# A change to a kernel

A Trainium2 kernel in raw Bass. Each change is traced through the code before it is run; then its result is given, and at the end why.

## The inputs

From the reference program:

~~~python
D_MODEL = 1024
BATCH = 1
SEQ = 1024
DEPTH = 1
CTX_LEN = 256
GRID_W = 64
N_MOD = 6
EPS = 1e-6
GLA_HEADS = 4
GLA_DK = 64
GLA_DV = 128
GLA_LR = 16
GLA_TAU = 16.0
GLA_CHUNK = 64
ML_HEADS = 4
ML_DH = 128
ML_CHUNK = 64
CONV_K = 3
N_GROUPS = 4
EXP_PER_GROUP = 8
N_EXPERTS = N_GROUPS * EXP_PER_GROUP
TOP_K = 2
D_EXPERT = 512
MOE_BLOCK = 128
GLA_QK_W = GLA_HEADS * GLA_DK
GLA_V_W = GLA_HEADS * GLA_DV
ML_W = ML_HEADS * ML_DH
MIX_W = GLA_V_W + ML_W
IN_SPLITS = (GLA_QK_W, GLA_QK_W, GLA_V_W, GLA_V_W, 2 * GLA_LR, 2 * ML_W, ML_W, ML_W, 2 * ML_HEADS, 2 * ML_HEADS)
IN_W = sum(IN_SPLITS)
MIX_WIDTH = 512
N_BRANCH = 4
MLA_HEADS = 8
QK_NOPE = 64
QK_ROPE = 32
V_HEAD = 64
Q_LORA = 384
KV_LORA = 256
ROPE_THETA = 10000.0
Q_BLOCK = 128
POOL_WINDOWS = (2, 4, 8, 16)
POOL_GROUP = MIX_WIDTH // 4
SSD_HEADS = 8
SSD_HEADDIM = 64
SSD_GROUPS = 2
SSD_STATE = 64
SSD_CHUNK = 128
CONV_WIDTH = 4
SSD_XBC = SSD_HEADS * SSD_HEADDIM + 2 * SSD_GROUPS * SSD_STATE
LRU_BLOCKS = 8
def setup_inputs(seed=0):
    out = dict(first_inputs(seed))
    for name, value in second_inputs(seed + 1).items():
        if name != "x":
            out[name + "_2"] = value
    return out
def setup_inputs(seed=0):
    import zlib
    import numpy as np
    out = dict(_drawn_inputs(seed))
    spreads = {}
    factors = {'ml_conv_b': 8.0,
     'ml_i_b': 8.0,
     'ml_norm_g': 3.014,
     'router_group_b': 3.49,
     'router_expert_b': 4.253,
     'q_norm_2': 8.0,
     'kv_norm_2': 8.0,
     'ssd_conv_b_2': 48.168,
     'ssd_d_2': 39.336,
     'lru_conv_b_2': 12.986,
     'lru_b_a_2': 200.0,
     'lru_b_i_2': 64.0,
     'g_ple_2': 200.0,
     'pool_scale_2': 5.961,
     'ssd_dt_bias_2': 64.0,
     'ssd_a_log_2': 8.0,
     'ssd_norm_2': 8.0,
     'lru_w_a_2': 2.925,
     'g_mlp_2': 3.628}
    for name, (base, spread) in spreads.items():
        noise = np.random.default_rng([zlib.crc32(name.encode()), seed]).standard_normal(out[name].shape)
        drawn = base * np.exp(spread * noise) if base else spread * noise
        out[name] = __import__('jax').numpy.asarray(drawn.astype(out[name].dtype))
    for name, factor in factors.items():
        out[name] = (out[name] * factor).astype(out[name].dtype)
    return out
~~~

## The kernel

This version passes the check below. Parts that the changes do not touch are left out, as marked.

~~~python
import math
from contextlib import ExitStack
import numpy as np
import concourse.bass as bass
from concourse import mybir
F32 = mybir.dt.float32
I32 = mybir.dt.int32
F32R = mybir.dt.float32r
U32 = mybir.dt.uint32
ALU = mybir.AluOpType
ACT = mybir.ActivationFunctionType
AX = mybir.AxisListType
P = 128
# ... lines 14 to 18 left out
CH = 128
# ... lines 20 to 23 left out
BANK = 512
# ... lines 25 to 41 left out
    def sem(self, name):
        self.used.append(self.nc.alloc_semaphore(f"{self.name}_{name}"))
        return self.used[-1]
# ... lines 45 to 47 left out
    def __init__(self, eng, sem, n=0):
        self.eng, self.sem, self.n = eng, sem, n
# ... lines 50 to 108 left out
def gemm(nc, name, w, kt, nt, rhs, total, evac, evac_on="scalar", out_dram=None, side_dram=None):
    cs = chunks_of(total)
    nb = len(cs)
    with Stage(nc, name) as s:
        W = Weights(nc, s, w, kt * P, nt)
        ob = [s.sb(f"o{j}", [P, total]) for j in range(2)] if out_dram is not None else None
        xb = [s.sb(f"x{j}", [P, total]) for j in range(2)] if side_dram is not None else None
        ps = [[s.ps(f"p{j}_{c}") for c in range(nb)] for j in range(2)]
        summed, out_taken, stored, x_in = s.sems("summed", 2), s.sems("taken", 2), s.sems("stored", 2), s.sems("x_in", 2)
# ... lines 118 to 169 left out
def gemm_tokens(nc, name, w, groups, width, h, hl, t0, nt, out_dram, beside=None):
# ... lines 171 to 173 left out
    with Stage(nc, name) as s:
# ... lines 175 to 179 left out
        w_in, summed, taken, stored = s.sems("w_in", 2), s.sem("summed"), s.sem("taken"), s.sems("stored", 4)
        rounded, parted = s.sem("rounded"), s.sem("parted")
        cut = [slice(x * half, (x + 1) * half) for x in range(2)]
# ... lines 183 to 239 left out
def gemm_small(nc, name, w, kt, nt, rhs, total, evac, evac_on="scalar", out_dram=None, side=None, side_dram=None, unroll=2):
    cs = chunks_of(total)
    nb = len(cs)
    with Stage(nc, name) as s:
        wb = [s.sb(f"w{j}", [P, kt * P]) for j in range(unroll)]
        ob = [s.sb(f"o{j}", [P, total]) for j in range(unroll)] if out_dram is not None else None
        xb = [s.sb(f"x{j}", [P, total]) for j in range(unroll)] if side_dram is not None else None
        ps = [[s.ps(f"p{j}_{c}") for c in range(nb)] for j in range(unroll)]
        w_in, summed, out_taken = s.sems("w_in", unroll), s.sems("summed", unroll), s.sems("taken", unroll)
# ... lines 249 to 298 left out
def norm_channels(nc, name, src, total, dst, gain, shift, ones, width=D):
    kt = width // P
    cs = chunks_of(total)
    with Stage(nc, name) as s:
# ... lines 303 to 305 left out
        squared, used, summed = s.sem("squared"), s.sem("used"), s.sem("summed")
        meant, rooted, scaled, own = s.sem("meant"), s.sem("rooted"), s.sem("scaled"), s.sem("own")
        with nc.Block() as block:
            @block.scalar
            def _(act):
                n = 0
                for a, m in cs:
                    for k in range(kt):
                        if n >= 2:
                            act.wait_ge(used, n - 1)
                        nc.scalar.activation(sq[n % 2][:, 0:m], src[:, k, a:a + m], ACT.Square).then_inc(squared, 1)
# ... lines 317 to 334 left out
            def _(dve):
# ... lines 336 to 342 left out
                for k in range(kt):
                    nc.vector.tensor_tensor(dst[:, k, 0:total], src[:, k, 0:total], rs[:], ALU.mult).then_inc(scaled, 1)
def norm_split(nc, name, src, total, high, rest, gain, shift, ones):
    cs = chunks_of(total)
    with Stage(nc, name) as s:
# ... lines 348 to 353 left out
        with nc.Block() as block:
            @block.scalar
            def _(act):
                n = 0
                for a, m in cs:
                    for k in range(KD):
                        if n >= 2:
                            act.wait_ge(used, n - 1)
                        nc.scalar.activation(sq[n % 2][:, 0:m], src[:, k, a:a + m], ACT.Square).then_inc(squared, 1)
# ... lines 363 to 381 left out
            def _(dve):
# ... lines 383 to 389 left out
                for k in range(KD + 1):
                    if k < KD:
                        if k >= 2:
                            dve.wait_ge(gained, 2 * (k - 1))
                        nc.vector.tensor_tensor(t[k % 2][:], src[:, k, 0:total], rs[:], ALU.mult).then_inc(scaled, 1)
# ... lines 395 to 407 left out
        turned, own = s.sem("turned"), s.sem("own")
# ... lines 409 to 455 left out
            own = z.sem("own")
# ... lines 457 to 475 left out
class GridConv:
# ... lines 477 to 485 left out
        self.summed, self.gated, self.done, self.stored, self.own = (
            s.sems("summed", 2), s.sems("gated", 2), s.sems("done", 2), s.sems("stored", 2), s.sem("own"))
        self.steps = 0
    def load(self, sp, n):
        j = n % 2
        if n == 0:
            for dst, src in ((self.w, "conv_w"), (self.b, "conv_b"), (self.post, "conv_post")):
                sp.dma_start(dst[:], self.A[src]).then_inc(self.consts, 16)
# ... lines 494 to 502 left out
        V, j, rows = self.nc.vector, n % 2, self.ROWS
# ... lines 504 to 532 left out
def gla_gates(nc, A, R, qk, fac, room, room2):
    cs = chunks_of(TOT)
    with Stage(nc, "gg") as s:
# ... lines 536 to 544 left out
        got, summed, exped, own, zeroed = s.sem("got"), s.sem("summed"), s.sem("exped"), s.sem("own"), s.sem("zeroed")
        per = len(cs) + 13
        with nc.Block() as block:
            @block.sync
            def _(sp):
                for dst, src in ((lr[:], R["z_cm"][12]), (up[:], A["gla_up_w"]), (upb[:], A["gla_up_b"]),
# ... lines 551 to 553 left out
                    sp.dma_start(dst, src).then_inc(got, 16)
# ... lines 555 to 571 left out
            def _(dve):
                dve.wait_ge(got, 96)
                st = Steps(dve, own)
                for n in range(4):
# ... lines 576 to 580 left out
                    dve.wait_ge(exped, 5 * n + 2)
# ... lines 582 to 594 left out
                    dve.wait_ge(exped, 5 * n + 5)
# ... lines 596 to 605 left out
            def _(act):
                for n in range(4):
                    start = per * n
                    act.wait_ge(own, start + len(cs) + 1)
                    nc.scalar.activation(u[:], u[:], ACT.Exp).then_inc(exped, 1)
                    act.wait_ge(exped, 5 * n + 1)
                    nc.scalar.activation(u[:], u[:], ACT.Ln, bias=1.0).then_inc(exped, 1)
                    act.wait_ge(own, start + len(cs) + 8)
                    nc.scalar.activation(e[:], u[:], ACT.Exp).then_inc(exped, 1)
                    act.wait_ge(exped, 5 * n + 3)
                    nc.scalar.activation(u[:], u[:], ACT.Exp, scale=-1.0).then_inc(exped, 1)
                    nc.scalar.activation(f[:], f[:], ACT.Exp).then_inc(exped, 1)
def gla_scan(nc, A, R, qk, fac, v, out, C):
    with Stage(nc, "gs") as s:
# ... lines 620 to 626 left out
        cut, att_done, kt_done, masked, kt_taken, mid_done, o_done, stepped, o_taken, own = (
            s.sem(x) for x in ("cut", "att_done", "kt_done", "masked", "kt_taken", "mid_done", "o_done", "stepped", "o_taken", "own"))
# ... lines 629 to 634 left out
        with nc.Block() as block:
            @block.vector
            def _(dve):
# ... lines 638 to 641 left out
                def emit(n, c, i):
                    st = Steps(dve, own, n * n_own + 2)
                    dve.wait_ge(stepped, n)
                    for d in range(2):
                        ins = nc.vector.tensor_copy(cur[:, d], qk[:, d, bass.ds(c[d], 1)].rearrange("p a t q c -> p (a t) q c"))
                        ins.then_inc(cut, 1)
                    if i is not None:
                        nc.vector.tensor_tensor(mid[:], state[:], factor(n, 0).broadcast_to([P, 4, GLA_DV]), ALU.mult).then_inc(mid_done, 1)
                        dve.wait_ge(att_done, i + 1)
                        nc.vector.memset(seen[:], 0.0)
                        for d in range(2):
                            nc.vector.copy_predicated(att[:, d], C["keep"][:, d].unsqueeze(1).broadcast_to([P, GLA_H, CH]),
                                                      pa[:, d].rearrange("p (h t) -> p h t", t=CH)).then_inc(masked, 1)
# ... lines 655 to 665 left out
            def _(pe):
                def emit(n, c, i):
                    pe.wait_ge(cut, n * 2 + 2)
# ... lines 669 to 677 left out
                    if i is not None:
                        pe.wait_ge(masked, i * 2 + 2)
# ... lines 680 to 694 left out
            def _(act):
                def emit(n, c, i):
                    act.wait_ge(kt_done, n + 1)
                    act.wait_ge(stepped, n)
                    nc.scalar.activation(kt[:], pk[:], ACT.Copy).then_inc(kt_taken, 1)
                    if i is not None:
                        act.wait_ge(o_done, i + 1)
                        for d in range(2):
                            nc.scalar.activation(out[:, d, bass.ds(c[d] - NCC, 1), :], po[d][:], ACT.Copy).then_inc(o_taken, 1)
                steps(emit, act)
def mlstm_gates(nc, A, R, negm, cols, C):
    R64 = 64
    with Stage(nc, "mg") as s:
# ... lines 708 to 710 left out
        zeroed, got, exped, rows, turned, own = (s.sem(x) for x in ("zeroed", "got", "exped", "rows", "turned", "own"))
        with nc.Block() as block:
# ... lines 713 to 722 left out
            def _(dve):
# ... lines 724 to 731 left out
                dve.wait_ge(exped, 2)
# ... lines 733 to 755 left out
            def _(act):
                act.wait_ge(own, 3)
                nc.scalar.activation(t[:], t[:], ACT.Exp).then_inc(exped, 1)
                act.wait_ge(exped, 1)
                nc.scalar.activation(t[:], t[:], ACT.Ln, bias=1.0).then_inc(exped, 1)
                act.wait_ge(own, 18)
                nc.scalar.activation(cols[:, 1], cols[:, 1], ACT.Exp).then_inc(exped, 1)
# ... lines 763 to 772 left out
def mlstm_scan(nc, A, R, negm, cols, v, out, C):
    H = ML_H
    heads = lambda x: x.rearrange("p (h t) -> p h t", h=H)
    wide = lambda x: x.unsqueeze(2).broadcast_to([P, H, CH])
# ... lines 777 to 796 left out
    with Stage(nc, "ms") as s:
# ... lines 798 to 800 left out
        got, start = s.sem("got"), s.sem("start")
        with nc.Block() as block:
# ... lines 803 to 808 left out
            def _(act):
                act.wait_ge(got, 48)
                def cut(w, n, c, i):
                    act.wait_ge(w.stepped, n)
                    nc.scalar.activation(w.kcur[:], k[:, :, bass.ds(c * CH, CH)], ACT.Copy).then_inc(w.k_cut, 1)
# ... lines 814 to 821 left out
            def _(dve):
# ... lines 823 to 843 left out
                        st.then(V.tensor_tensor(w.arg[:], w.arg[:], C["cut"][:, w.d].unsqueeze(1).broadcast_to([P, H, CH]), ALU.min))
                    V.tensor_scalar(w.mbefore[:], mend, -1.0, None, ALU.mult).then_inc(w.args, 1)
                def weigh(w, n, c, i):
                    e = n if i is None else i * 3 + NCC
                    if i is not None:
# ... lines 849 to 852 left out
                        V.tensor_tensor(w.pt[:], w.arg[:], heads(w.pq[:]), ALU.mult).then_inc(w.weighed, 1)
                    dve.wait_ge(w.exps, e + (1 if i is None else 3))
                    dve.wait_ge(w.kt_done, n + 1)
                    V.tensor_tensor(w.kw[:], heads(w.pk[:]), wide(w.kd[:, 0]), ALU.mult).then_inc(w.kw_done, 1)
# ... lines 857 to 915 left out
def mixer_norm(nc, A, R, out, mixT, C):
    H = 8
# ... lines 918 to 924 left out
        got, rooted, meant, sig_done, sig_used, y_done, turned, moved, own = (
            s.sem(x) for x in ("got", "rooted", "meant", "sig_done", "sig_used", "y_done", "turned", "moved", "own"))
# ... lines 927 to 982 left out
def router_logits(nc, A, R, h, L, C):
    with Stage(nc, "rl") as s:
# ... lines 985 to 987 left out
        got, logits, biased, turned, moved, stored = s.sem("got"), s.sem("logits"), s.sem("biased"), s.sem("turned"), s.sem("moved"), s.sems("stored", 2)
        with nc.Block() as block:
            @block.sync
            def _(sp):
                sp.dma_start(w[:], A["router_w"]).then_inc(got, 16)
                sp.dma_start(b[:], A["router_b"].broadcast_to([P, NG + NE])).then_inc(got, 16)
# ... lines 994 to 1019 left out
            def _(act):
                for c in range(NCX):
# ... lines 1022 to 1024 left out
                    for x in range(2):
                        nc.scalar.activation(row[c % 2][:, x * BANK:(x + 1) * BANK], pt[c % 2][x][:], ACT.Copy).then_inc(moved, 1)
def route(nc, A, R, L, dest, wt, owner, pairs, C):
    G2 = [P, NCX, NG, EG]
    with Stage(nc, "rt") as s:
# ... lines 1030 to 1034 left out
        before = s.sb("before", [P, NE])
# ... lines 1036 to 1039 left out
        got, hots, counted, exps, placed, filled, noted, scattered, own = (
            s.sem(x) for x in ("got", "hots", "counted", "exps", "placed", "filled", "noted", "scattered", "own"))
        with nc.Block() as block:
            @block.sync
            def _(sp):
                sp.dma_start(ids[:], A["expert_ids"].broadcast_to([P, NE])).then_inc(got, 16)
                sp.dma_start(bids[:], A["block_ids"].broadcast_to([P, NBLK + 2])).then_inc(got, 16)
# ... lines 1047 to 1138 left out
def experts(nc, A, R, owner, pairs, C):
    with Stage(nc, "ex") as s:
# ... lines 1141 to 1146 left out
        px, ph, py = ([s.ps(f"{n}{j}") for j in range(2)] for n in ("px", "ph", "py"))
# ... lines 1148 to 1155 left out
        with nc.Block() as block:
# ... lines 1157 to 1159 left out
            def _(sp):
# ... lines 1161 to 1169 left out
                sp.dma_start(R["yrows"][NE * SLOT:NBLK * SLOT, :].rearrange("(b p) n -> p b n", p=P),
                             y[:].unsqueeze(1).broadcast_to([P, NBLK - NE, D])).then_inc(cleared, 16)
# ... lines 1172 to 1194 left out
            def _(pe):
# ... lines 1196 to 1208 left out
                with pe.Fori(0, n) as i:
                    for j in range(2):
# ... lines 1211 to 1223 left out
                        for g in range(2):
                            cut = slice(g * BANK, (g + 1) * BANK)
# ... lines 1226 to 1229 left out
            def _(act):
                S = nc.scalar
                def high(m, dst, cs=range(4)):
                    for c in cs:
                        act.wait_ge(raw_in[c], m * 16 + 16)
                        S.activation(chunk(dst, c), raw[c][:], ACT.Copy).then_inc(rounded, 1)
                def rows_high(b):
                    for g in range(2):
                        act.wait_ge(turned, b * 2 + g + 1)
                        S.activation(xh[:, 4 * g:4 * g + 4, :], turn(px[g]), ACT.Copy).then_inc(xh_done, 1)
# ... lines 1240 to 1243 left out
                with act.Fori(0, n) as i:
                    for j in range(2):
# ... lines 1246 to 1252 left out
                        S.activation(hh[:], turn(pt), ACT.Copy).then_inc(hh_done, 1)
# ... lines 1254 to 1258 left out
                        S.activation(y[:, 0:BANK], py[0][:], ACT.Copy).then_inc(taken, 1)
# ... lines 1260 to 1262 left out
            def _(dve):
                V = nc.vector
                def rest(m, dst, dst_high, cs=range(4)):
                    for c in cs:
                        dve.wait_ge(rounded, m * 4 + c + 1)
                        V.tensor_tensor(chunk(dst, c), raw[c][:], chunk(dst_high, c).bitcast(F32), ALU.subtract).then_inc(left, 1)
# ... lines 1269 to 1300 left out
        got, mixed, turned, added, own = s.sems("got", 2), s.sem("mixed"), s.sem("turned"), s.sem("added"), s.sem("own")
# ... lines 1302 to 1332 left out
def first_block(nc, A, R, C):
    with Stage(nc, "b1") as s:
# ... lines 1335 to 1358 left out
        with Stage(nc, "moe") as m:
            dest, wt, owner, pairs = m.sb("dest", [P, NCX, 2], I32), m.sb("wt", [P, NCX, 2]), m.sb("owner", [P, NBLK + 2], I32), m.sb("pairs", [P, 1], I32)
            with Stage(nc, "route") as q:
                x, h, gain = q.sb("x", [P, KD, SEQ]), q.sb("h", [P, KD, SEQ]), q.sb("gain", [P, 2, KD])
                L = q.sb("L", [P, NCX, NG + NE])
                own = q.sem("own")
# ... lines 1365 to 1388 left out
def rope_tables(nc, A, cosf, sinf):
    with Stage(nc, "rope") as s:
        pos, inv = s.sb("pos", [P, SEQ], I32), s.sb("inv", [P, 1])
        got, angled, own = s.sem("got"), s.sem("angled"), s.sem("own")
        with nc.Block() as block:
            @block.sync
            def _(sp):
                sp.dma_start(pos[:], A["positions"].broadcast_to([P, SEQ])).then_inc(got, 16)
# ... lines 1397 to 1422 left out
        swapped, taken, own = s.sem("swapped"), s.sem("taken"), s.sem("own")
# ... lines 1424 to 1441 left out
def attention(nc, q, k, v, o, C):
    QB = SEQ // P
    SCALE = (NOPE + ROPE) ** -0.5
    with Stage(nc, "at") as s:
# ... lines 1446 to 1451 left out
        cut, scored, maxed, exped, turned, moved, summed, taken, own = (
            s.sem(x) for x in ("cut", "scored", "maxed", "exped", "turned", "moved", "summed", "taken", "own"))
        NT = sum(-(-(b + 1) // 4) for b in range(QB))
        before = [sum(-(-(x + 1) // 4) for x in range(b)) for b in range(QB)]
        with nc.Block() as block:
            @block.scalar
            def _(act):
                with act.Fori(0, MH // 2) as i:
                    for j in range(2):
                        hd = i * 2 + j
                        act.wait_ge(summed, hd * QB)
                        nc.scalar.activation(qc[j][:], q[:, bass.ds(hd, 1), :].rearrange("p a t -> p (a t)"), ACT.Copy).then_inc(cut, 1)
                        for b in range(QB):
                            n, w = hd * QB + b, (b + 1) * P
                            act.wait_ge(maxed, n + 1)
                            nc.scalar.activation(pr[b % 2][:, 0:w], S[b % 2][:, 0:w], ACT.Exp, bias=mx[b % 2][:, 1:2], scale=SCALE,
                                                 accum_out=sm[b % 2][:, 0:1]).then_inc(exped, 1)
                            act.wait_ge(exped, n + 1)
                            for g in range(-(-(b + 1) // 4)):
                                m = min(4, b + 1 - 4 * g)
                                act.wait_ge(turned, hd * NT + before[b] + g + 1)
                                nc.scalar.activation(pT[b % 2][:, g * BANK:g * BANK + m * P], T[(before[b] + g) % 2][:, 0:m * P], ACT.Copy).then_inc(moved, 1)
            @block.vector
            def _(dve):
                V = nc.vector
                with dve.Fori(0, MH // 2) as i:
                    for j in range(2):
                        hd = i * 2 + j
                        st = Steps(dve, own, hd * (3 * QB))
                        def greatest(b):
                            n, w = hd * QB + b, (b + 1) * P
                            dve.wait_ge(scored, n + 1)
                            st.then(V.tensor_tensor(S[b % 2][:, w - P:w], S[b % 2][:, w - P:w], C["cutq"][:], ALU.add))
                            st.then(V.reduce_max(mx[b % 2][:, 0:1], S[b % 2][:, 0:w], AX.X))
                            V.tensor_scalar(mx[b % 2][:, 1:2], mx[b % 2][:, 0:1], -SCALE, None, ALU.mult).then_inc(maxed, 1)
                        greatest(0)
                        for b in range(QB):
                            if b + 1 < QB:
                                greatest(b + 1)
                            dve.wait_ge(exped, hd * QB + b + 1)
                            st.then(V.reciprocal(sm[b % 2][:, 1:2], sm[b % 2][:, 0:1]))
                            dve.wait_ge(summed, hd * QB + b + 1)
                            V.tensor_scalar(o[:, b, bass.ds(hd * VH, VH)], O[b % 2][:, 0:VH], sm[b % 2][:, 1:2], None, ALU.mult).then_inc(taken, 1)
            @block.tensor
            def _(pe):
                with pe.Fori(0, MH // 2) as i:
                    for j in range(2):
                        hd = i * 2 + j
                        pe.wait_ge(cut, hd + 1)
                        def score(b):
                            w = (b + 1) * P
                            for a, m in chunks_of(w):
                                mm = nc.tensor.matmul(S[b % 2][:, a:a + m], qc[j][:, b * P:(b + 1) * P], k[:, bass.ds(hd, 1), a:a + m], start=True, stop=True)
# ... lines 1505 to 1514 stand in the diff
                                    pe.wait_ge(moved, hd * NT + before[b] + g - 1)
# ... lines 1516 to 1521 stand in the diff
                            for x in range(b + 1):
                                mm = nc.tensor.matmul(O[b % 2][:, 0:VH], pT[b % 2][:, x * P:(x + 1) * P], v[:, x, bass.ds(hd * VH, VH)], start=(x == 0), stop=(x == b))
                            mm.then_inc(summed, 1)
def to_channels(nc, name, o, nt, nk, dst, gain, C):
    with Stage(nc, name) as s:
        cur, out = s.sb("cur", [P, nk * P]), s.sb("out", [P, nk, nt * P])
        g = s.sb("g", [P, nk])
        ps = s.ps("ps")
        cut, turned, moved, got = s.sem("cut"), s.sem("turned"), s.sem("moved"), s.sem("got")
        with nc.Block() as block:
            @block.vector
            def _(dve):
                with dve.Fori(0, nt) as i:
                    dve.wait_ge(turned, i)
                    nc.vector.tensor_copy(cur[:], o[:, bass.ds(i, 1), :].rearrange("p a n -> p (a n)")).then_inc(cut, 1)
            @block.tensor
            def _(pe):
                with pe.Fori(0, nt) as i:
                    pe.wait_ge(cut, i + 1)
# ... lines 1541 to 1545 left out
            def _(act):
# ... lines 1547 to 1549 left out
                with act.Fori(0, nt) as i:
                    act.wait_ge(turned, i + 1)
                    for k in range(nk):
                        nc.scalar.activation(out[:, k, bass.ds(i * P, P)], ps[:, k * P:(k + 1) * P], ACT.Copy,
                                             scale=1.0 if gain is None else g[:, k:k + 1]).then_inc(moved, 1)
                act.wait_ge(moved, nt * nk)
                act.dma_start(dst.rearrange("k p t -> p k t"), out[:]).then_inc(got, 16)
                act.wait_ge(got, 16 if gain is None else 32)
def mla(nc, A, R, C):
    with Stage(nc, "mla") as s:
        q, k, v = s.sb("q", [P, MH, SEQ]), s.sb("k", [P, MH, SEQ]), s.sb("v", [P, SEQ // P, MH * VH])
        with Stage(nc, "mlp") as m:
# ... lines 1562 to 1570 left out
            gemm_small(nc, "uq", A["w_uq"], 3, MH, lambda n, a, w: cq[:, n, a:a + w], SEQ,
                 lambda ns, out, ps, n, a, w, side: nc.scalar.activation(q[:, bass.ds(n, 1), a:a + w], ps.unsqueeze(1), ACT.Copy))
            rotate(nc, "rotq", q, MH, cosf, sinf, swap)
            rotate(nc, "rotk", kr, 1, cosf, sinf, swap)
            gemm_small(nc, "uk", A["w_uk"], 2, MH, lambda n, a, w: ckv[:, n, a:a + w], SEQ,
                 lambda ns, out, ps, n, a, w, side: nc.vector.tensor_tensor(k[:, bass.ds(n, 1), a:a + w], ps.unsqueeze(1), kr[:, :, a:a + w], ALU.add), evac_on="vector")
            with Stage(nc, "uv") as u:
                ps = [u.ps(f"p{c}") for c in range(SEQ // P)]
                summed, moved = u.sem("summed"), u.sem("moved")
                with nc.Block() as block:
# ... lines 1581 to 1587 left out
                    def _(act):
                        for c in range(SEQ // P):
                            act.wait_ge(summed, c + 1)
                            nc.scalar.activation(v[:, c, :], ps[c][:], ACT.Copy).then_inc(moved, 1)
# ... lines 1592 to 1594 left out
def pool_mixer(nc, A, R, C):
    PAD = 16
    with Stage(nc, "po") as s:
# ... lines 1598 to 1602 left out
        got, pooled, summed, own, moved = s.sem("got"), s.sem("pooled"), s.sem("summed"), s.sem("own"), s.sem("moved")
        with nc.Block() as block:
            @block.sync
            def _(sp):
                for a, b in ((u[:], R["u"][U_POOL:U_POOL + 4].rearrange("n p t -> p n t")), (inv[:], A["pool_inv"].rearrange("(o g) t -> o g t", o=1).broadcast_to([P, 4, SEQ])),
# ... lines 1608 to 1613 left out
            def _(dve):
# ... lines 1615 to 1618 left out
                for g in range(4):
                    st.then(V.tensor_copy(buf[0][:, PAD:], u[:, g, :]))
                    src = 0
                    for j in range(g + 1):
                        dst = 1 + j % 2
                        st.then(V.tensor_tensor(buf[dst][:, PAD:], buf[src][:, PAD:], buf[src][:, PAD - 2 ** j:PAD - 2 ** j + SEQ], ALU.add))
                        src = dst
                    st.then(V.tensor_tensor(d[:, g, :], buf[src][:, PAD:], inv[:, g, :], ALU.mult))
# ... lines 1627 to 1634 left out
            def _(act):
                act.wait_ge(got, 64)
                for n in range(8):
                    act.wait_ge(summed, n + 1)
                    nc.scalar.activation(y[:, n // 2, n % 2 * BANK:(n % 2 + 1) * BANK], ps[n][:], ACT.Copy, scale=sc[:, n // 2:n // 2 + 1]).then_inc(moved, 1)
# ... lines 1640 to 1643 left out
def rglru(nc, A, R, C):
    with Stage(nc, "lr") as s:
# ... lines 1646 to 1651 left out
        got, x_in, convd, summed, gated, ready, own, stored, done, act_own, gelued = (
            s.sem("got"), s.sems("x_in", 2), *(s.sem(n) for n in ("convd", "summed", "gated", "ready", "own", "stored", "done", "act_own", "gelued")))
        with nc.Block() as block:
# ... lines 1655 to 1664 left out
            def _(dve):
# ... lines 1666 to 1674 left out
                for n in range(4):
# ... lines 1676 to 1679 left out
                    V.tensor_scalar(r[:], r[:], lam[:, n:n + 1], None, ALU.mult).then_inc(ready, 1)
# ... lines 1681 to 1684 left out
                    V.tensor_copy(it[:], t[:]).then_inc(ready, 1)
# ... lines 1686 to 1698 left out
            def _(act):
# ... lines 1700 to 1705 left out
                for n in range(4):
                    for c in range(4):
                        act.wait_ge(summed, 4 * n + c + 1)
                        dst, b = (r, ba) if c < 2 else (it, bi)
                        S.activation(dst[:, c % 2 * BANK:(c % 2 + 1) * BANK], ps[c][:], ACT.Sigmoid, bias=b[:, n:n + 1]).then_inc(gated, 1)
                    act.wait_ge(ready, 2 * n + 1)
# ... lines 1712 to 1715 left out
                    act.wait_ge(ready, 2 * n + 2)
# ... lines 1717 to 1720 left out
SH, SHD, SDN = 8, 64, 64
NCK = SEQ // P
def ssd_conv(nc, A, R, xt, bt, bch, cz, C):
    with Stage(nc, "sc") as s:
# ... lines 1725 to 1728 left out
        got, x_in, own, convd, silu, cut, turned, moved, padded = (s.sem("got"), s.sems("x_in", 2), *(s.sem(n) for n in (
            "own", "convd", "silu", "cut", "turned", "moved", "padded")))
        with nc.Block() as block:
# ... lines 1732 to 1740 left out
            def _(dve):
# ... lines 1742 to 1744 left out
                st.then(V.memset(cz[:], 0.0))
# ... lines 1746 to 1750 left out
                with dve.Fori(0, NCK) as i:
                    dve.wait_ge(silu, 6)
                    dve.wait_ge(turned, i)
                    V.tensor_copy(cur[:], xo[:, 0:5, bass.ds(i * P, P)]).then_inc(cut, 1)
                V.tensor_copy(bch[:], xo[:, 4, :]).then_inc(padded, 1)
                for g in range(2):
                    V.tensor_copy(cz[g * 64:g * 64 + 64, g, :], xo[g * 64:g * 64 + 64, 5, :]).then_inc(padded, 1)
                dve.wait_ge(padded, 3)
            @block.scalar
            def _(act):
# ... lines 1761 to 1764 left out
                with act.Fori(0, NCK) as i:
                    act.wait_ge(turned, i + 1)
                    nc.scalar.activation(xt[:, bass.ds(i, 1), :], ps[:, 0:BANK].unsqueeze(1), ACT.Copy).then_inc(moved, 1)
                    nc.scalar.activation(bt[:, bass.ds(i, 1), :], ps[:, BANK:BANK + P].unsqueeze(1), ACT.Copy).then_inc(moved, 1)
            @block.tensor
            def _(pe):
                with pe.Fori(0, NCK) as i:
                    pe.wait_ge(cut, i + 1)
# ... lines 1773 to 1776 left out
def ssd_decays(nc, A, R, dt, a, acs, tot, eacs, back, incl, C):
    with Stage(nc, "sa") as s:
        al, bi, u = s.sb("al", [P, SH]), s.sb("bi", [P, SH]), s.sb("u", [P, NCK, SH])
        dtr = s.sb("dtr", [SH, SEQ])
        ps, pt, pd = s.ps("ps"), s.ps("pt"), s.ps("pd")
        turned = s.sem("turned")
        got, own, ready, exped, summed = (s.sem(n) for n in ("got", "own", "ready", "exped", "summed"))
        with nc.Block() as block:
            @block.sync
            def _(sp):
                sp.dma_start(dtr[:], R["u"][U_KR, NOPE + ROPE:NOPE + ROPE + SH, :]).then_inc(got, 16)
                sp.dma_start(al[:], A["ssd_a_log"].broadcast_to([P, SH])).then_inc(got, 16)
                sp.dma_start(bi[:], A["ssd_dt_bias"].broadcast_to([P, SH])).then_inc(got, 16)
            @block.vector
            def _(dve):
                V, st = nc.vector, Steps(dve, own)
                over = lambda x: x[:].unsqueeze(1).broadcast_to([P, NCK, SH])
# ... lines 1794 to 1796 left out
                st.then(V.tensor_tensor(dt[:], pd[:, 0:NCK * SH].rearrange("p (c h) -> p c h", h=SH), over(bi), ALU.add))
                V.scalar_tensor_tensor(u[:], dt[:], -1.0, dt[:], ALU.mult, ALU.min).then_inc(ready, 1)
                dve.wait_ge(exped, 3)
                st.then(V.scalar_tensor_tensor(dt[:], dt[:], 0.0, u[:], ALU.max, ALU.add))
                st.then(V.scalar_tensor_tensor(a[:], dt[:], -1.0, over(al), ALU.mult, ALU.mult))
                V.tensor_copy(al[:], al[:]).then_inc(ready, 1)
                dve.wait_ge(summed, 2)
                flat = lambda x: x[:].rearrange("p c h -> p (c h)")
                st.then(V.tensor_copy(flat(acs), ps[:, 0:NCK * SH]))
                st.then(V.tensor_copy(flat(tot), pt[:, 0:NCK * SH]))
                V.tensor_tensor(back[:], tot[:], acs[:], ALU.subtract).then_inc(ready, 1)
            @block.tensor
            def _(pe):
                pe.wait_ge(got, 48)
                for c in range(NCK):
                    mm = nc.tensor.transpose(pd[:, c * SH:(c + 1) * SH], dtr[:, c * P:(c + 1) * P], C["ident"][0:SH, 0:SH])
                mm.then_inc(turned, 1)
                pe.wait_ge(ready, 2)
                nc.tensor.matmul(ps[:, 0:NCK * SH], incl[:], a[:].rearrange("p c h -> p (c h)"), start=True, stop=True).then_inc(summed, 1)
                nc.tensor.matmul(pt[:, 0:NCK * SH], C["ones"][:], a[:].rearrange("p c h -> p (c h)"), start=True, stop=True).then_inc(summed, 1)
            @block.scalar
            def _(act):
                S = nc.scalar
                act.wait_ge(got, 48)
                S.activation(al[:], al[:], ACT.Exp).then_inc(exped, 1)
                act.wait_ge(ready, 1)
                S.activation(u[:], u[:], ACT.Exp).then_inc(exped, 1)
                act.wait_ge(exped, 2)
                S.activation(u[:], u[:], ACT.Ln, bias=1.0).then_inc(exped, 1)
                act.wait_ge(ready, 3)
                S.activation(eacs[:], acs[:], ACT.Exp).then_inc(exped, 1)
                S.activation(back[:], back[:], ACT.Exp).then_inc(exped, 1)
                S.activation(tot[:], tot[:], ACT.Exp).then_inc(exped, 1)
def ssd(nc, A, R, C):
    with Stage(nc, "sd") as s:
        xt, y = s.sb("xt", [P, NCK, SH * SHD]), s.sb("y", [P, NCK, SH * SHD])
        bt, bch, cz = s.sb("bt", [P, NCK, P]), s.sb("bch", [P, SEQ]), s.sb("cz", [P, 2, SEQ])
        dt, a, acs, tot, eacs, back = (s.sb(n, [P, NCK, SH]) for n in ("dt", "a", "acs", "tot", "eacs", "back"))
        incl = s.sb("incl", [P, P])
        ssd_conv(nc, A, R, xt, bt, bch, cz, C)
        ssd_decays(nc, A, R, dt, a, acs, tot, eacs, back, incl, C)
        with Stage(nc, "ss") as q:
            abc, L, M = q.sb("abc", [P, SH, P]), q.sb("L", [P, SH, P]), q.sb("M", [P, SH, P])
            bc, btc, cc = q.sb("bc", [P, P]), q.sb("btc", [P, P]), q.sb("cc", [P, 2, P])
# ... lines 1841 to 1848 stand in the diff
                @block.sync
                def _(sp):
                    sp.dma_start(d8[:], A["ssd_d"].broadcast_to([P, SH])).then_inc(got, 16)
                @block.vector
                def _(dve):
                    V = nc.vector
                    dve.wait_ge(got, 16)
                    V.tensor_copy(heads(dsk[:]), d8[:].unsqueeze(2).broadcast_to([P, SH, SHD])).then_inc(own, 1)
                    V.memset(S[:], 0.0).then_inc(own, 1)
                    dve.wait_ge(own, 2)
                    with dve.Fori(0, NCK) as i:
                        st = Steps(dve, own, i * 8 + 2)
# ... lines 1861 to 1872 stand in the diff
                        st.then(V.tensor_tensor(t[:], at(xt).rearrange("p a n -> p (a n)"), dsk[:], ALU.mult))
                        dve.wait_ge(exped, i + 1)
                        dve.wait_ge(rowed, i * 2 + 2)
                        for g in range(2):
                            V.tensor_tensor(M[:, 4 * g:4 * g + 4, :], L[:, 4 * g:4 * g + 4, :],
                                            cb[:, g * P:(g + 1) * P].unsqueeze(1).broadcast_to([P, 4, P]), ALU.mult).then_inc(masked, 1)
                        dve.wait_ge(summed, i * 3 + 1)
                        st.then(V.tensor_tensor(heads(y_i), heads(yo[:]), wide(at(eacs)), ALU.mult))
                        st.then(V.tensor_tensor(y_i, y_i, t[:], ALU.add))
                        st.then(V.tensor_tensor(heads(S[:]), heads(S[:]), wide(at(tot)), ALU.mult))
                        dve.wait_ge(summed, i * 3 + 2)
                        st.then(V.tensor_tensor(S[:], S[:], new[:], ALU.add))
                        dve.wait_ge(summed, i * 3 + 3)
                        st.then(V.tensor_tensor(y_i, y_i, yd[:], ALU.add))
                @block.tensor
# ... lines 1888 to 1904 stand in the diff
                            mm = mmul(yd[:, h * SHD:(h + 1) * SHD], M[:, h, :], xdt[:, h * SHD:(h + 1) * SHD], start=True, stop=True)
                        mm.then_inc(summed, 1)
# ... lines 1907 to 1912 stand in the diff
            z, ms = q.sb("z", [P, NCK, SH * SHD]), q.sb("ms", [P, NCK])
            got, own, silu, rooted = (q.sem(n) for n in ("got", "own", "silu", "rooted"))
            with nc.Block() as block:
                @block.sync
                def _(sp):
                    sp.dma_start(z[:], R["z2"][0].rearrange("(c p) n -> p c n", p=P)).then_inc(got, 16)
                @block.scalar
                def _(act):
                    act.wait_ge(got, 16)
                    nc.scalar.activation(z[:], z[:], ACT.Silu).then_inc(silu, 1)
                    act.wait_ge(own, 4)
                    nc.scalar.activation(ms[:], ms[:], ACT.Sqrt).then_inc(rooted, 1)
                @block.vector
                def _(dve):
                    V, st = nc.vector, Steps(dve, own)
                    dve.wait_ge(silu, 1)
                    st.then(V.tensor_tensor(y[:], y[:], z[:], ALU.mult))
                    st.then(V.tensor_tensor(z[:], y[:], y[:], ALU.mult))
                    st.then(V.reduce_sum(ms[:], z[:], AX.X))
                    st.then(V.tensor_scalar(ms[:], ms[:], 1.0 / (SH * SHD), EPS, ALU.mult, ALU.add))
                    dve.wait_ge(rooted, 1)
                    st.then(V.reciprocal(ms[:], ms[:]))
                    st.then(V.tensor_tensor(y[:], y[:], ms[:].unsqueeze(2).broadcast_to([P, NCK, SH * SHD]), ALU.mult))
        to_channels(nc, "sdo", y, NCK, 4, R["y"][8:12], A["ssd_norm"], C)
def gated_products(nc, name, w, kb, h, y, turns, acc):
    with Stage(nc, name) as s:
# ... lines 1939 to 1942 left out
        py = [s.ps(f"y{j}", [P, 2 * BANK]) for j in range(2)]
        summed, gated, taken, own = s.sem("summed"), s.sem("gated"), s.sems("taken", 2), s.sem("own")
        y_in, y_high, y_split = s.sem("y_in"), s.sem("y_high"), s.sem("y_split")
        with nc.Block() as block:
# ... lines 1947 to 1953 left out
            def _(pe):
                for b in range(turns):
                    with pe.Fori(0, KD // 2) as i:
                        for j in range(2):
                            pe.wait_ge(W.split[j], i + b * KD // 2 + 1)
                            pe.wait_ge(taken[j], i + b * KD // 2)
                            for c in range(2):
                                cut = slice(c * BANK, (c + 1) * BANK)
                                for k in range(KD):
                                    mm = product3(nc, ps[j][:, cut], W.tile(j, k), (h[0][:, k, cut], h[1][:, k, cut]), k == 0, k == KD - 1)
                            mm.then_inc(summed, 1)
                            pe.wait_ge(y_split, (b + 1) * kb)
                            for c in range(2):
                                cut = slice(c * BANK, (c + 1) * BANK)
                                for k in range(kb):
                                    mm = product3(nc, py[j][:, cut], W.tile(j, KD + k), (yh[:, k, cut], yl[:, k, cut]), k == 0, k == kb - 1)
                            mm.then_inc(W.used[j], 1)
            @block.scalar
            def _(act):
                act.dma_start(yr[:], y(0)).then_inc(y_in, 16)
                for b in range(turns):
# ... lines 1975 to 1977 left out
                    for k in range(kb):
                        nc.scalar.activation(yh[:, k], yr[:, k], ACT.Copy).then_inc(y_high, 1)
# ... lines 1980 to 2003 left out
def second_block(nc, A, R, C, out):
    tiles_of = lambda r: r.rearrange("k p t -> p k t")
    with Stage(nc, "b2") as s:
# ... lines 2007 to 2013 left out
        gemm(nc, "u1", A["w_in2"], KD, N_U, pair, SEQ, lambda ns, out, ps, n, a, m, side: ns.activation(out, ps, ACT.Copy), out_dram=R["u"])
# ... lines 2015 to 2019 left out
        with Stage(nc, "out5") as f:
# ... lines 2021 to 2023 left out
            gemm(nc, "wo2", A["w_out2"], KD, KD, pair, SEQ,
                 lambda ns, out, ps, n, a, w, side: ns.tensor_tensor(x[:, bass.ds(n, 1), a:a + w], ps.unsqueeze(1), side.unsqueeze(1), ALU.add),
# ... lines 2026 to 2041 left out
def feed_forward(nc, A, pair, x):
    with Stage(nc, "ff") as s:
# ... lines 2044 to 2049 left out
        with nc.Block() as block:
# ... lines 2051 to 2073 left out
            def _(act):
                for q in range(4):
                    with act.Fori(0, half) as i:
                        for j in range(2):
# ... lines 2078 to 2080 left out
                            nc.scalar.activation(t[j][:], ps[j][:].unsqueeze(1), ACT.Relu).then_inc(taken[j], 1)
                            act.wait_ge(squared, n + q * KD + 1)
                            nc.scalar.activation(hidh[:, bass.ds(n, 1), :], t[j][:], ACT.Copy).then_inc(rounded, 1)
            @block.vector
            def _(dve):
                for q in range(4):
# ... lines 2087 to 2093 left out
                    with dve.Fori(0, half) as i:
                        for j in range(2):
                            dve.wait_ge(W.used[j], i + (q * KD + half + 1))
                            onto = x[:, bass.ds(i * 2 + j, 1), :]
                            nc.vector.tensor_tensor(onto, onto, ps[j][:].unsqueeze(1), ALU.add).then_inc(taken[j], 1)
SCRATCH = dict(z_cm=(CM1, P, TOT), z_v=(2, TOT, 512), z_g=(2, SEQ, 512), mqk=(8, P, TOT),
               x1=(KD, P, SEQ), h2rows=(SEQ, D), yrows=(NBLK * SLOT, D),
               u=(N_U, P, SEQ), y=(16, P, SEQ), z2=(1, SEQ, MH * VH), xa=(KD, P, SEQ), xb=(KD, P, SEQ))
def program(nc, A, out):
    R = {k: nc.dram_tensor(k, shape, F32, kind="Internal").ap() for k, shape in SCRATCH.items()}
    R["slots"] = nc.dram_tensor("slots", ((NBLK + 1) * SLOT, 16), I32, kind="Internal").ap()
    with Stage(nc, "all") as s:
        C = {k: s.sb(k, shape, dt) for k, shape, dt in (
            ("keep", [P, 2, P], I32), ("cut", [P, 2, P], F32), ("cutq", [P, P], F32), ("ident", [P, P], F32),
# ... lines 2108 to 2239 left out
~~~

## The check

Each version is built for the chip and then run in the instruction-level simulator with its race detector on. The run must end, and the outputs must be finite and agree with the reference within bounds. A version can fail by a data race, a semaphore race, a deadlock, NaN or inf, wrong values, a read of memory that it has not written, or a refusal by the build. The simulator fills memory that was never written with NaN and refuses most reads of bytes that still belong to an earlier tile.

## Change 1, to the kernel above

~~~diff
--- before.py
+++ after.py
@@ -1505,10 +1505,9 @@
                             mm.then_inc(scored, 1)
                         pe.wait_ge(taken, hd * QB)
                         score(0)
+                        score(1)
                         for b in range(QB):
                             n = hd * QB + b
-                            if b + 1 < QB:
-                                score(b + 1)
                             pe.wait_ge(exped, n + 1)
                             for g in range(-(-(b + 1) // 4)):
                                 if before[b] + g >= 2:
@@ -1516,6 +1515,8 @@
                                 for x in range(4 * g, min(4 * g + 4, b + 1)):
                                     mm = nc.tensor.transpose(T[(before[b] + g) % 2][:, (x - 4 * g) * P:(x - 4 * g + 1) * P], pr[b % 2][:, x * P:(x + 1) * P], C["ident"][:])
                                 mm.then_inc(turned, 1)
+                            if b + 2 < QB:
+                                score(b + 2)
                             pe.wait_ge(moved, hd * NT + before[b] + -(-(b + 1) // 4))
                             if b >= 2:
                                 pe.wait_ge(taken, n - 1)
@@ -1841,8 +1842,8 @@
             xdt, xb, S, t, dsk = (q.sb(n, [P, SH * SHD]) for n in ("xdt", "xb", "S", "t", "dsk"))
             d8 = q.sb("d8", [P, SH])
             rows, cb, yd, yo, new = q.ps("rows", [P, 2 * BANK]), q.ps("cb"), q.ps("yd"), q.ps("yo"), q.ps("new")
-            got, own, cut, rowed, ready, exped, masked, summed, updated = (q.sem(n) for n in (
-                "got", "own", "cut", "rowed", "ready", "exped", "masked", "summed", "updated"))
+            got, own, cut, rowed, ready, exped, masked, summed, xb_done = (q.sem(n) for n in (
+                "got", "own", "cut", "rowed", "ready", "exped", "masked", "summed", "xb_done"))
             heads = lambda x: x.rearrange("p (h d) -> p h d", h=SH)
             wide = lambda x: x.rearrange("p c h -> p (c h)").unsqueeze(2).broadcast_to([P, SH, SHD])
             with nc.Block() as block:
@@ -1861,12 +1862,8 @@
                         at = lambda x: x[:, bass.ds(i, 1), :]
                         x_i = heads(at(xt).rearrange("p a n -> p (a n)"))
                         y_i = at(y).rearrange("p a n -> p (a n)")
-                        V.tensor_copy(abc[:], at(a).rearrange("p c h -> p (c h)").unsqueeze(2).broadcast_to([P, SH, P])).then_inc(cut, 1)
-                        V.tensor_copy(bc[:], bch[:, bass.ds(i * P, P)]).then_inc(cut, 1)
-                        V.tensor_copy(cc[:], cz[:, :, bass.ds(i * P, P)]).then_inc(cut, 1)
-                        V.tensor_copy(btc[:], at(bt).rearrange("p a n -> p (a n)")).then_inc(cut, 1)
                         st.then(V.tensor_tensor(heads(xdt[:]), x_i, wide(at(dt)), ALU.mult))
-                        V.tensor_tensor(heads(xb[:]), heads(xdt[:]), wide(at(back)), ALU.mult).then_inc(cut, 1)
+                        V.tensor_tensor(heads(xb[:]), heads(xdt[:]), wide(at(back)), ALU.mult).then_inc(xb_done, 1)
                         dve.wait_ge(rowed, i * 2 + 1)
                         st.then(V.tensor_tensor(L[:], heads(rows[:]), at(acs).rearrange("p c h -> p (c h)").unsqueeze(2).broadcast_to([P, SH, P]), ALU.subtract))
                         V.tensor_tensor(L[:], L[:], C["cut"][:, 0:1, :].broadcast_to([P, SH, P]), ALU.min).then_inc(ready, 1)
@@ -1888,17 +1885,19 @@
                 def _(pe):
                     mmul = nc.tensor.matmul
                     with pe.Fori(0, NCK) as i:
-                        pe.wait_ge(cut, i * 5 + 5)
-                        pe.wait_ge(own, i * 8 + 2)
+                        pe.wait_ge(cut, i * 4 + 4)
+                        pe.wait_ge(masked, i * 2)
                         for h in range(SH):
                             mm = mmul(rows[:, h * P:(h + 1) * P], abc[:, h, :], incl[:], start=True, stop=True)
                         mm.then_inc(rowed, 1)
                         for g in range(2):
                             mm = mmul(cb[:, g * P:(g + 1) * P], bc[:], cc[:, g, :], start=True, stop=True)
                         mm.then_inc(rowed, 1)
+                        pe.wait_ge(own, i * 8 + 2)
                         for g in range(2):
                             mm = mmul(yo[:, g * 256:(g + 1) * 256], cc[:, g, :], S[:, g * 256:(g + 1) * 256], start=True, stop=True)
                         mm.then_inc(summed, 1)
+                        pe.wait_ge(xb_done, i + 1)
                         mmul(new[:], btc[:], xb[:], start=True, stop=True).then_inc(summed, 1)
                         pe.wait_ge(masked, i * 2 + 2)
                         for h in range(SH):
@@ -1907,6 +1906,11 @@
                 @block.scalar
                 def _(act):
                     with act.Fori(0, NCK) as i:
+                        at = lambda x: x[:, bass.ds(i, 1), :].rearrange("p a n -> p (a n)")
+                        act.wait_ge(summed, i * 3)
+                        for dst, src in ((abc, at(a).unsqueeze(2).broadcast_to([P, SH, P])), (bc, bch[:, bass.ds(i * P, P)]),
+                                         (cc, cz[:, :, bass.ds(i * P, P)]), (btc, at(bt))):
+                            nc.scalar.activation(dst[:], src, ACT.Copy).then_inc(cut, 1)
                         act.wait_ge(ready, i + 1)
                         nc.scalar.activation(L[:], L[:], ACT.Exp).then_inc(exped, 1)
         with Stage(nc, "sg") as q:
~~~

### Trace

1. The hunks in order.
 - Attention, PE: `score(1)` now runs before the loop. `score(b + 1)` leaves the head of the trip, and `score(b + 2)` follows the transposes. Touches `S[0]`, `S[1]`, `scored`, `exped`.
 - ssd names: `updated` goes and `xb_done` comes; nine semaphores before and after.
 - ssd DVE: four copies into `abc`, `bc`, `cc`, `btc` go. `xb` now increments `xb_done` instead of `cut`.
 - ssd PE: `cut` wait becomes `i * 4 + 4`, `masked` wait `i * 2` is added, the `own` wait moves below the `rowed` matmuls, and an `xb_done` wait stands before `new`.
 - ssd ACT: waits `summed` at `i * 3`, makes the four copies, increments `cut` each time, then does the old Exp.

2. Attention: does a score overwrite an `S` still being read? At b=0, PE issues `score(0)` and `score(1)` into `S[0]` and `S[1]`, then `pe.wait_ge(exped, n + 1)`, the transposes of `pr[0]`, and `score(2)` into `S[0]`. The Exp of block 0 is the last reader of `S[0]`, and its completion gives `exped` n+1. DVE's `cutq` add, `reduce_max` and the `mx` scaling precede `maxed`, which that Exp waited for. Middle trip b=3: `exped` 4 (head 0), then `score(5)` into `S[1]`; the Exp of 3 has read it. Last: b=5 issues `score(7)`; b=6 and 7 issue none. Eight scores per head, in order, so `scored` n+1 still means block b.

3. Across heads: `pe.wait_ge(taken, hd * QB)` stands before both early scores. For hd=1 the value 8 means DVE finished block 7's output, for which it waited `exped` 8 and `summed` 8. So both `S[0]` (block 6) and `S[1]` (block 7) are free. `qc[j]` is covered by `cut` hd+1, waited for above both scores. The early `score(1)` closes.

4. Can PE, ACT and DVE lock up here? DVE at b=0 does `greatest(0)`, `greatest(1)` (needs `scored` 2, now issued with no further wait), then waits `exped` 1. ACT's Exp 0 needs `maxed` 1. PE transposes after `exped` 1, which feeds ACT's `moved`. `score(2)` needs nothing more. PE then waits `moved` and issues the O matmuls. DVE gets `summed` 1, gives `taken` 1, and enters `greatest(2)` with `scored` 3 already issued. At b=7 the `taken` wait is n-1, block 5's product, already reachable. No cycle.

5. Do T and `pT` keep their cover? T slots still wait `moved` at `before[b] + g - 1`. `pT[b % 2]` is rewritten for block b after `turned` for b, and those transposes come after the O matmuls of b-2 on PE. The Trainium skill's TensorE page says matmuls start and complete in program order, so those reads are over. Score writes touch `S`, while T and O are separate PSUM tiles; DVE or ACT meanwhile work on the other `S`.

6. ssd `cut`: only ACT increments it, four per trip. For i=0 PE needs 4, for i=3 16, for i=7 32; ACT has given exactly 4(i+1) by then. ACT cannot run ahead into the next trip, since it waits `summed` at 3(i+1), which needs that PE trip to end. No foreign increment can fill the count.

7. Are `abc`, `bc`, `cc`, `btc` overwritten too early? At i=1 ACT waits `summed` 3: the last yd matmul of trip 0. By the program order of step 5, the rows, cb, yo and new matmuls before it are complete, so all four tiles are free. First trip: wait for 0, no earlier reader. Their sources `a`, `bch`, `cz`, `bt` come from earlier Blocks and nothing in this Block writes them.

8. Operands of the ACT copies: `at(a)` is [128, 8], unsqueezed and broadcast to [128, 8, 128], equal to `abc`. `bch` slice and `at(bt)` are [128, 128]; the `cz` slice is [128, 2, 128]. All are SBUF F32 on partition 0 up, with zero step only in a free dim. `i` is ACT's own loop value, and `at` is used within its trip. Copy sits in every table set by the ScalarE page, so no function change arises beside Exp.

9. Does moving the `own` wait expose `rows` or `cb`? PE writes `rows` for trip i after `masked` 2i. DVE's read of `rows`, the L subtract, is a `st.then` step before `ready`; the M products reading `cb` are the `masked` increments themselves. For i=1, `masked` 2 means both are past. PE may now write `rows` while DVE reads `new` or `yd`: those are separate `q.ps` tiles, so not the same bank.

10. Are `yo`, `new`, `yd` and `S` still guarded? `pe.wait_ge(own, i * 8 + 2)` precedes the yo matmuls. DVE steps per trip: xdt, L, t, y product, y+t, S·tot, S+new, y+yd: eight. Thus 10 at i=1 covers every read of these banks and the final write of `S`; 2 at i=0 covers the memset and `dsk`. The last trip needs 58, which trip 6 supplies.

11. `xb` and `xdt`: PE waits `xb_done` i+1, given by the `xb` product, before `new`. `xdt` is an earlier DVE step than `masked` 2i+2, which precedes yd. For the rewrite at trip i+1, DVE passed `dve.wait_ge(summed, i * 3 + 3)` in trip i, after both matmuls. Losing the four DVE copies carried no wait away with them.

12. Cycle check on ssd: ACT copies (summed 3i) → PE rows → `rowed` → DVE L → `ready` → ACT Exp → `exped` → DVE M → `masked` → PE yd. PE's `own` needs only trip i-1's DVE, and the rest of that trip waits on PE work already issued. `updated` has no use in the lines of this Block.

13. Forecast: no fault found. The riskiest new access is ACT's refill of `abc`, `bc`, `cc`, `btc` against PE reads, closed by `act.wait_ge(summed, i * 3)`; next is the early `rows` write, closed by `pe.wait_ge(masked, i * 2)`. The values computed are the same, so a pass is expected.

Verdict before the run: it passes the check (chance of passing: 92 in 100).

### Result

The version passed the check.

## Why change 1 passed

A near version deadlocked:

~~~text
DeadlockException: Deadlock detected!
simulate(): machine quiescent with 6 timeline(s) still parked — deadlock:
  Core 0: DVE waits for PE, PE waits for ACT, ACT waits for DVE.
  The program has branches, so an instruction said to be still to come may never run.
  Core 0: DVE is stuck at I-9819 (RegisterAlu, just before kernel.py:1868): ss_rowed (Sem104) is 0 and must be >= 1. PE I-9899 (Matmult, kernel.py:1891) would add 1, but comes 8 instructions after I-14330, where PE is stuck; 1 more instruction would add to it.
[cut]
~~~

From that version to this one:

~~~diff
--- before.py
+++ after.py
@@ -1886,6 +1886,6 @@
                     mmul = nc.tensor.matmul
                     with pe.Fori(0, NCK) as i:
-                        pe.wait_ge(cut, i * 5 + 5)
-                        pe.wait_ge(own, i * 8 + 2)
+                        pe.wait_ge(cut, i * 4 + 4)
+                        pe.wait_ge(masked, i * 2)
                         for h in range(SH):
                             mm = mmul(rows[:, h * P:(h + 1) * P], abc[:, h, :], incl[:], start=True, stop=True)
~~~

The change moves the four cut copies to ACT, so `cut` gains four per trip, and moves the fifth increment to `xb_done`. The PE wait must therefore ask for `i * 4 + 4`, and it does: 4 at i=0, 32 at i=7.

The near version kept `pe.wait_ge(cut, i * 5 + 5)`. At i=0 only four increments can arrive, since ACT then stops at `act.wait_ge(ready, i + 1)`. PE waits for a fifth, `rowed` stays 0, DVE stops at `dve.wait_ge(rowed, i * 2 + 1)`, and `ready` never comes. The message shows this ring: "DVE waits for PE, PE waits for ACT, ACT waits for DVE", with `ss_rowed` 0 and needing 1. The printed part does not name PE's semaphore, but it says that PE waits for ACT, and of the semaphores that PE waits on in this loop ACT increments only `cut`; the `own` wait for 2 at i=0 is met by the `tensor_copy` into `dsk` and the memset.

The same two lines replace the early `own` wait by `pe.wait_ge(masked, i * 2)`, which keeps PE from rewriting `rows` and `cb` before DVE has read them. The rule, from the code: a wait's target must not exceed the increments that its producers can make before they themselves depend on work of the waiting engine that comes after this wait, and it must be high enough to cover the work that it guards.

The trace in hindsight. The forecast was right. Step 6 decided it: `cut` has one producer, four increments per trip, and PE asks for 4(i+1). Step 12 walked the very ring that the near version's message names, and step 9 gave the cover for `rows` and `cb`. Recounted, steps 6, 7, 9 and 10 hold: `cut` 4, 16, 32; `summed` 3 at i=1; eight `own` steps per trip, 10 at i=1 and 58 at the last trip. In step 11 the `xdt` step precedes `masked`, as the printed DVE order shows. The pass settles the doubt over the moved waits in the simulator only; a chip run is not run.

To carry over. When producers of a counted semaphore move to another engine or some increments go to a new semaphore, recount the increments per trip against every wait target, and check that each producing engine can reach that count before any wait of its own that needs work of the waiting engine after that target's wait.
